# A change to a kernel

A Trainium2 kernel in Tile. Each change is traced through the code before it is run; then its result is given, and at the end why.

## The inputs

From the reference program:

~~~python
D_MODEL = 1024
BATCH = 1
SEQ = 512
DEPTH = 1
GRID_W = 64
CTX_LEN = 256
N_ADA = 6
HG_HEADS = 8
HG_DK = 128
HG_DV = 128
HG_CHUNK = 64
CONV_CH = 1024
CONV_K = 31
ATT_HEADS = 8
ATT_KV_HEADS = 4
ATT_GROUP = ATT_HEADS // ATT_KV_HEADS
HEAD_DIM = 128
ROPE_THETA = 10000.0
Q_BLOCK = 128
PEER_HEADS = 8
PEER_NKEYS = 128
PEER_EXPERTS = PEER_NKEYS * PEER_NKEYS
PEER_DQ = 256
PEER_TOPK = 16
PEER_BLOCK = 128
N_BRANCH = 3
EPS = 1e-6
ALPHA = (2 * DEPTH) ** 0.25
BETA = (8 * DEPTH) ** -0.25
IN_SPLITS = (
    ('hg_q', HG_HEADS * HG_DK),
    ('hg_f_fwd', HG_HEADS * HG_DK),
    ('hg_f_bwd', HG_HEADS * HG_DK),
    ('hg_i', HG_HEADS * HG_DV),
    ('hg_g', HG_HEADS * HG_DV),
    ('conv_glu', 2 * CONV_CH),
    ('att_q', ATT_HEADS * HEAD_DIM),
    ('att_k', ATT_KV_HEADS * HEAD_DIM),
    ('att_v', ATT_KV_HEADS * HEAD_DIM),
    ('merge_gate', N_BRANCH * D_MODEL),
)
IN_WIDTH = sum(w for _, w in IN_SPLITS)
_first_inputs = setup_inputs
~~~

The reference program's inputs, by name, type and shape:

~~~text
x: float32 [1, 512, 1024]
c: float32 [1, 1024]
ctx: float32 [1, 256, 1024]
c_ctx: float32 [1024]
w_ada: float32 [1, 1024, 6144]
b_ada: float32 [1, 6144]
w_in: float32 [1, 1024, 12288]
hg_lb_logits: float32 [1, 2, 1024]
hg_norm_g: float32 [1, 128]
w_hg_o: float32 [1, 1024, 1024]
conv_dw: float32 [1, 31, 1024]
conv_b: float32 [1, 1024]
conv_ln_g: float32 [1, 1024]
conv_ln_b: float32 [1, 1024]
w_conv_o: float32 [1, 1024, 1024]
att_qn_g: float32 [1, 128]
att_kn_g: float32 [1, 128]
w_att_o: float32 [1, 1024, 1024]
w_out: float32 [1, 1024, 1024]
ln1_g: float32 [1, 1024]
ln1_b: float32 [1, 1024]
peer_wq: float32 [1, 1024, 2048]
peer_k1: float32 [1, 128, 128]
peer_k2: float32 [1, 128, 128]
peer_u: float32 [1, 16384, 1024]
peer_v: float32 [1, 16384, 1024]
ln2_g: float32 [1, 1024]
ln2_b: float32 [1, 1024]
~~~

## The kernel

This version passes the check below. Parts that the changes do not touch are left out, as marked.

~~~python
from contextlib import ExitStack
from functools import partial
import numpy as np
import concourse.bass as bass
import concourse.tile as tile
from concourse import mybir
from concourse.masks import make_identity
F32 = mybir.dt.float32
F32R = mybir.dt.float32r
I32 = mybir.dt.int32
U32 = mybir.dt.uint32
U8 = mybir.dt.uint8
# ... lines 13 to 19 left out
T, TC, D, KT = 512, 256, 1024, 8
NB, NBC = T // 128, TC // 128
H = 8
# ... lines 23 to 26 left out
TINY = float(np.finfo(np.float32).tiny)
LEVELS = (1, 2, 4, 8, 16, 32, 64)
Z_Q, Z_FF, Z_FB, Z_I, Z_G, Z_CA, Z_CG, Z_AQ, Z_AK, Z_AV, Z_MG = 0, 8, 16, 24, 32, 40, 48, 56, 64, 68, 72
def host_layout(inp):
    f = np.float32
    a = {k: np.asarray(v) for k, v in inp.items()}
    def cols(w, n):
        w = w.reshape(KT, 128, w.shape[-1] // n, n)
        return np.ascontiguousarray(w.transpose(2, 1, 0, 3))
    def part(v):
        return np.ascontiguousarray(v.reshape(-1, 128).T)
    o = {}
    o['xT'] = np.ascontiguousarray(a['x'][0].T.reshape(KT, 128, T).transpose(1, 0, 2))
# ... lines 40 to 46 stand in the diff
    o['lbl'] = np.ascontiguousarray(a['hg_lb_logits'][0].reshape(2, H, 128).transpose(2, 0, 1))
    o['hg_g'] = np.ascontiguousarray(a['hg_norm_g'].T)
    for n in ('w_hg_o', 'w_conv_o', 'w_att_o'):
        o[n] = cols(a[n][0], 128)
    o['w_out'] = cols(a['w_out'][0], 512)
    o['ln1c'] = np.ascontiguousarray(np.stack([part(a['ln1_g'][0]), part(a['ln1_b'][0])], -1))
    o['dw'] = np.ascontiguousarray(a['conv_dw'][0].T.reshape(KT, 128, 31).transpose(1, 0, 2))
    o['cb'] = part(a['conv_b'][0])
    o['clg'] = part(a['conv_ln_g'][0])
    o['clb'] = part(a['conv_ln_b'][0])
    for n in ('att_qn_g', 'att_kn_g', 'ln1_g', 'ln1_b', 'ln2_g', 'ln2_b'):
        o[n] = np.ascontiguousarray(a[n])
    o['wq'] = cols(a['peer_wq'][0], 128)
    pu, pv = a['peer_u'][0].reshape(128, 128, KT, 128), a['peer_v'][0].reshape(128, 128, D)
    o['uT'] = np.ascontiguousarray(pu.transpose(0, 3, 2, 1)).reshape(128, 128, D)
    o['u'] = np.ascontiguousarray(a['peer_u'][0])
    o['v'] = np.ascontiguousarray(a['peer_v'][0])
    o['iota'] = np.broadcast_to(np.arange(128, dtype=f), (128, 128)).copy()
    o['k12T'] = np.ascontiguousarray(np.stack([a['peer_k1'][0].T, a['peer_k2'][0].T], 1))
    t = np.arange(T)
    row, col = (t // 64).astype(f), (t % 64).astype(f)
    inv = (10000.0 ** (-np.arange(32, dtype=f) / 32)).astype(f)
    ang = np.concatenate([row[:, None] * inv, col[:, None] * inv], -1).astype(f)
    cos = np.repeat(np.cos(ang), 2, -1).astype(f)
    sin = np.repeat(np.sin(ang), 2, -1).astype(f)
    sin[:, 0::2] *= -1
    o['cosT'] = np.ascontiguousarray(cos.T)
    o['sinT'] = np.ascontiguousarray(sin.T)
    d = np.arange(128)
    o['swap'] = (d[:, None] == (d ^ 1)[None]).astype(f)
    o['iotac'] = np.broadcast_to(np.repeat(np.arange(NCAND, dtype=f), TOPK), (128, NCAND * TOPK)).copy()
    s = np.arange(128)
# ... lines 79 to 81 left out
def body(tc, I, O):
    nc = tc.nc
    V, A, P, G = nc.vector, nc.scalar, nc.tensor, nc.gpsimd
# ... lines 85 to 87 left out
    def rowbc(src, n):
        return bass.AP(tensor=src.tensor, offset=src.offset, ap=[[0, 128], [1, n]])
    es = ExitStack()
    const = es.enter_context(tc.tile_pool(name="const", bufs=1))
    wes = ExitStack()
    wp = es.enter_context(tc.tile_pool(name="w", bufs=8))
# ... lines 94 to 101 left out
    def wload(src, subs=(V, V), raw=None):
        raw = wp.tile([128, KT, 128], F32, name="wraw", bufs=3) if raw is None else raw
        if src is not None:
            nc.sync.dma_start(raw, src)
        his, los = [], []
        for i in range(2):
            r = raw[:, 4 * i:4 * i + 4, :]
            hi = wp.tile([128, 4, 128], F32R, name="whi")
            A.activation(hi, r, AF.Copy)
            lo = wp.tile([128, 4, 128], F32R, name="wlo")
            subs[i].tensor_sub(lo, r, hi.bitcast(F32))
            his.append(hi)
            los.append(lo)
        return his, los
    def split(hi, lo, src):
        A.activation(hi, src, AF.Copy)
        V.tensor_sub(lo, src, hi.bitcast(F32))
    def mm3(out, l, r, first, last):
        (lh, ll), (rh, rl) = l, r
        P.matmul(out, ll, rh, start=first, stop=False)
        P.matmul(out, lh, rl, start=False, stop=False)
        P.matmul(out, lh, rh, start=False, stop=last)
# ... lines 124 to 126 left out
    def pspow(out, ps, mul, tmp):
        V.tensor_scalar(tmp, ps, mul, EPS, op0=ALU.mult, op1=ALU.add)
        G.tensor_tensor(out, tmp, mhalf[:, :tmp.shape[-1]], op=ALU.pow)
    mod = const.tile([128, 48, 2], F32, name="mod")
    silc = const.tile([128, KT, 2], F32, name="silc")
    bada = const.tile([128, 48], F32, name="bada")
    cc = const.tile([128, KT, 2], F32, name="cc")
    nc.scalar.dma_start(cc, I['cc'])
    nc.scalar.dma_start(bada, I['b_ada'])
    A.activation(silc, cc, AF.Sigmoid)
# ... lines 137 to 142 left out
    def ada_src(t, q_):
        return I['w_ada'][t, :, q_ * 2:q_ * 2 + 2, :].rearrange("p k (a e) -> p (k a) e", e=128)
    def ada(t, pool, row, rbufs, weights, fine=False):
        ps = pmm.tile([128, 512], F32, name="mm")
        for q_ in range(4):
            his, los = weights(q_)
            for i in range(2):
                k = q_ * 2 + i
                hi, lo = [x[i].rearrange("p k e -> p (k e)") for x in (his, los)]
                P.matmul(ps[:4, :], silp[:, k, :], hi, start=k == 0, stop=False)
                P.matmul(ps[:2, :], silp[:, k, 0:2], lo, start=False, stop=k == KT - 1)
            if q_ < 3 or fine:
                yield
        row = pool.tile([128, 512], F32, name=row, bufs=rbufs)
        V.tensor_copy(row[:4, :], ps[:4, :])
        yield
        pt = pmm.tile([128, 4, 2], F32, name="mm")
        for i in range(4):
            P.matmul(pt[:, i, :], row[:4, i * 128:(i + 1) * 128], comb[:4, :], start=True, stop=True)
        if fine:
            yield
        V.tensor_tensor(mod[:, 4 * t:4 * t + 4, :], pt, bada[:, 4 * t:4 * t + 4, None].to_broadcast([128, 4, 2]), op=ALU.add)
        yield
# ... lines 166 to 171 left out
    chl = [cx.tile([128, KT, TC], F32R, name=n) for n in ("ch", "cl")]
# ... lines 173 to 176 left out
    nc.scalar.dma_start(hgn, I['hg_g'])
    dw = cst.tile([128, KT, 31], F32, name="dw")
    nc.scalar.dma_start(dw, I['dw'])
    chan = {}
    for n in ('cb', 'clg', 'clb'):
        chan[n] = cst.tile([128, KT], F32, name=n)
        nc.scalar.dma_start(chan[n], I[n])
    hcs = ExitStack()
    hc = hcs.enter_context(tc.tile_pool(name="hc", bufs=1))
# ... lines 186 to 188 left out
    mixp = mx.enter_context(tc.tile_pool(name="mixp", bufs=KT + 1, side="right"))
    usum = mixp.tile([128, T], F32, name="mix")
    mix = [mixp.tile([128, T], F32, name="mix") for _ in range(KT)]
    hs = ExitStack()
    hp = hs.enter_context(tc.tile_pool(name="hp", bufs=2))
    psc = hs.enter_context(tc.tile_pool(name="psc", bufs=2, space=PSUM))
    pms = hs.enter_context(tc.tile_pool(name="pms", bufs=3, space=PSUM))
    ET = mybir.EngineType
    manual = {ET.PE, ET.DVE, ET.Activation, ET.Pool}
    order = ExitStack()
    order.enter_context(tc.manual_schedule(engines=manual))
    todo, ready = [], []
    TABLE = {'hg': 'w_hg_o', 'conv': 'w_conv_o', 'att': 'w_att_o'}
# ... lines 202 to 214 stand in the diff
                pass
    loaded = []
    def preload():
        raw = wp.tile([128, KT, 128], F32, name="wraw", bufs=3)
        nc.sync.dma_start(raw, source(*todo[len(loaded)])[0])
        loaded.append(raw)
    def fetch_next(n=3):
# ... lines 222 to 227 stand in the diff
        tag, t_ = ready.pop(0)
        assert tag == w, (tag, w)
        return t_
    for h in range(-1, H):
        n = h + 1
        if h >= 0:
            want(('in', Z_CG + h), ('in', Z_CA + h))
        if h > 0:
            want(('in', Z_G + h - 1))
        if n < H:
            want(*[('in', z + n) for z in ((Z_I, Z_FF, Z_FB, Z_Q) if n else (Z_Q, Z_I, Z_FF, Z_FB))])
    want(*[('in', Z_MG + j) for j in range(6)])
    want(('in', Z_G + H - 1), ('in', Z_MG + 6), ('in', Z_MG + 7))
    want(*[('hg', j) for j in range(KT)])
    for j in range(KT):
        want(('in', Z_MG + KT + j), ('conv', j))
    want(*[('in', z) for z in (Z_AK, Z_AQ, Z_AV, Z_AQ + 1)])
    queue = [(t, q_) for t in range(4) for q_ in range(4)]
    raws = []
    def fetch_raw(n):
        while queue and len(raws) < n:
            t, q_ = queue.pop(0)
            name = ("KS", "QP", "S", "KS", "QP", "S", "F")[(t * 4 + q_) % 7]
            raw = hp.tile([128, KT, 128], F32, name=name, bufs=1 if name == "F" else 2)
            nc.sync.dma_start(raw, ada_src(t, q_))
            raws.append(raw)
    def fetch_inputs(ks, *srcs):
        for src, dst, n in srcs:
            nc.sync.dma_start(dst[:, ks[0]:ks[-1] + 1, :n], I[src][:, ks[0]:ks[-1] + 1, :])
    def ada_weights(q_):
        fetch_raw(7)
        return wload(None, (V, V) if not queue and not raws[1:] else (V, G), raws.pop(0))
    def modulated(src, dst, hl, j, n, ks):
        for k in range(ks[0], ks[-1] + 2):
            if k in ks:
                xm = dst[:, k, :n]
                V.tensor_scalar(xm, xm, mod[:, 8 + k, j:j + 1], mod[:, k, j:j + 1], op0=ALU.mult, op1=ALU.add)
                A.activation(hl[0][:, k, :], xm, AF.Copy)
            if k - 1 in ks:
                E = G if n == T and k in (4, 7) else V
                E.tensor_sub(hl[1][:, k - 1, :], dst[:, k - 1, :n], hl[0][:, k - 1, :].bitcast(F32))
            yield
    first = [ada(t, hp, "sg", 2, ada_weights, True) for t in range(4)]
    def go(*gens):
        for g in gens:
            next(g, None)
# ... lines 274 to 285 left out
    def inputs(h):
        w = feed('in', Z_I + h)
        parts = []
        for x, n, step in SEG:
# ... lines 290 to 293 left out
            parts.append((iT, n))
            yield
        hd[h].V = []
        for iT, n in parts:
            pt = pms.tile([128, n, 128], F32, name="ms")
            for b in range(n):
                P.transpose(pt[:, b, :], iT[:, b * 128:(b + 1) * 128], ident)
            v = hp.tile([128, n, 128], F32, name=f"V{n}", bufs=2 if n == NB else 1)
            A.activation(v, pt, AF.Copy)
            hd[h].V.append(v)
            yield
    def gates(ps, h, d, f, k, n):
        s = hp.tile([128, T], F32, name="sg")
        A.activation(s[:, :n], ps, AF.Sigmoid)
        V.tensor_scalar(f, s[:, :n], omlb[:, d, h:h + 1], lb[:, d, h:h + 1], op0=ALU.mult, op1=ALU.add)
        V.tensor_scalar(f, f, TINY, None, op0=ALU.max)
        s = hp.tile([128, T], F32, name="sg")
        A.activation(s[:, :n], ps, AF.Sigmoid, scale=-1.0)
        V.tensor_scalar(k, s[:, :n], omlb[:, d, h:h + 1], None, op0=ALU.mult)
    def direction(h, d):
# ... lines 314 to 318 left out
        w = feed('in', (Z_FF, Z_FB)[d] + h)
        ps = pmm.tile([128, T], F32, name="mm")
        yield from product(ps[:, :TC], w, chl, 4)
        fc = hp.tile([128, TC], F32, name="fc", bufs=1)
        kc = hp.tile([128, TC], F32, name="kc", bufs=1)
        gates(ps[:, :TC], h, d, fc, kc, TC)
        sc = hp.tile([128, TC + 1], F32, name="scan", bufs=1)
        if d == 0:
            V.memset(sc[:, TC:TC + 1], 1.0)
            V.tensor_tensor_scan(ap3(sc, TC - 1, [-1, TC]), ap3(fc, TC - 1, [-1, TC]), ap3(fc, TC - 1, [-1, TC]),
                                 initial=1.0, op0=ALU.mult, op1=ALU.bypass)
            V.tensor_mul(kc, kc, sc[:, 1:])
        else:
            V.memset(sc[:, 0:1], 1.0)
            V.tensor_tensor_scan(sc[:, 1:], fc, fc, initial=1.0, op0=ALU.mult, op1=ALU.bypass)
            V.tensor_mul(kc, kc, sc[:, :TC])
        yield
        ps = pmm.tile([128, T], F32, name="mm")
        p_ = product(ps, w, xhl, 2)
        for _ in range(3):
            next(p_)
            yield
        pt = pms.tile([128, NBC, 128], F32, name="ms")
        for b in range(NBC):
            P.transpose(pt[:, b, :], kc[:, b * 128:(b + 1) * 128], ident)
# ... lines 344 to 346 left out
        yield from p_
# ... lines 348 to 350 left out
        for b in range(NBC):
            P.matmul(ps, kt[:, b, :], x_.V[1][:, b, :], start=b == 0, stop=b == NBC - 1)
        V.tensor_copy(x_.S[:, d, 0 if d == 0 else NB - 1, :], ps)
        yield
    def query(h):
        x_ = hd[h]
        w = feed('in', Z_Q + h)
# ... lines 358 to 360 left out
        A.activation(s, ps, AF.Sigmoid)
# ... lines 362 to 371 left out
    def diagonal(h):
# ... lines 373 to 375 left out
        for b in range(NB):
            P.matmul(ps[:, b, :], x_.KM[:, b * 128:(b + 1) * 128], x_.q[:, b * 128:(b + 1) * 128], start=True, stop=True)
# ... lines 378 to 383 left out
    def level(h, li):
        x_, w_ = hd[h], LEVELS[li]
        x_.ps = psc.tile([128, NB, 128], F32, name="sc")
        for b in range(NB):
            P.matmul(x_.ps[:, b, :], x_.KM[:, b * 128:(b + 1) * 128],
                     ap3(x_.QP, T + b * 128, [2 * w_, 64 // w_], [w_ - T, 2], [1, w_]), start=True, stop=True)
    def wider_keys(h, li):
# ... lines 391 to 393 left out
        V.tensor_tensor(o, o, ap3(x_.tot, 1, [n - 1, 2], [2, n // 2], [0, w_]), op=ALU.mult)
    def wider_queries(h, li):
# ... lines 396 to 398 left out
        V.tensor_tensor(o, o, ap3(x_.tot, 0, [n + 1, 2], [2, n // 2], [0, w_]), op=ALU.mult)
        nt = hp.tile([128, 2, n // 2], F32, name=f"tot{w_}", bufs=1)
        V.tensor_tensor(nt, ap3(x_.tot, 0, [n, 2], [2, n // 2]), ap3(x_.tot, 1, [n, 2], [2, n // 2]), op=ALU.mult)
        x_.tot = nt
        V.copy_predicated(x_.scT, masks[:, li:li + 1, :].to_broadcast([128, NB, 128]), x_.ps)
    def states(h):
# ... lines 405 to 407 left out
        for d in range(2):
            pt = pms.tile([128, 3, 128], F32, name="ms")
            for j in range(3):
                b = j + d
                P.transpose(pt[:, j, :], x_.KS[:, d, b * 128:(b + 1) * 128], ident)
# ... lines 413 to 415 left out
        for d in range(2):
            for b in range(3):
                P.matmul(ps[d][:, b, :], KT_[:, 3 * d + b, :], Vx[:, b + d, :], start=True, stop=True)
        for j in range(3):
            for d, b, nb in ((0, j, j + 1), (1, 3 - j, 2 - j)):
                V.scalar_tensor_tensor(x_.S[:, d, nb, :], x_.S[:, d, b, :], x_.tot[:, d, b:b + 1], ps[d][:, b - d, :],
                                       op0=ALU.mult, op1=ALU.add)
        yield
        x_.oT = pms.tile([128, NB, 128], F32, name="ms")
        for b in range(NB):
            P.matmul(x_.oT[:, b, :], Vx[:, b, :], x_.scT[:, b, :], start=True, stop=False)
            for d in range(2):
                P.matmul(x_.oT[:, b, :], x_.S[:, d, b, :], x_.QP[:, d, b * 128:(b + 1) * 128], start=False, stop=d == 1)
# ... lines 429 to 432 left out
        for b in range(NB):
            P.matmul(st[:, b:b + 1], sq[:, b * 128:(b + 1) * 128], ones, start=True, stop=True)
# ... lines 435 to 441 left out
        for b in range(NB):
            P.matmul(bc[:, b, :], rs[:, b:b + 1].to_broadcast([128, 128]), ident, start=True, stop=True)
        V.tensor_mul(og[:, h, :], s, bc)
        yield
    def out_gate(h):
        w = feed('in', Z_G + h)
# ... lines 448 to 450 left out
        A.activation(s, ps, AF.Sigmoid)
        V.scalar_tensor_tensor(s, ps, hgn, s, op0=ALU.mult, op1=ALU.mult)
        yield
    def conv(j):
        ps = pmm.tile([128, T], F32, name="mm")
        yield from product(ps, feed('in', Z_CG + j), xhl, 2)
        s = hp.tile([128, T], F32, name="sg")
        A.activation(s, ps, AF.Sigmoid)
        yield
        ps = pmm.tile([128, T], F32, name="mm")
        yield from product(ps, feed('in', Z_CA + j), xhl, 2)
# ... lines 462 to 468 left out
    def taps(j):
        up, acc = hd[j].up, u[:, j, :]
        V.tensor_scalar(acc, up[:, :T], dw[:, j, 0:1], chan['cb'][:, j:j + 1], op0=ALU.mult, op1=ALU.add)
        yield
        for i in range(1, 31):
            V.scalar_tensor_tensor(acc, up[:, i:i + T], dw[:, j, i:i + 1], acc, op0=ALU.mult, op1=ALU.add)
            yield
        if j:
            G.tensor_add(usum, usum if j > 1 else u[:, 0, :], acc)
        yield
    def merge_gate(j):
        w = feed('in', Z_MG + j)
        ps = pmm.tile([128, T], F32, name="mm")
        yield from product(ps, w, xhl, 2)
        A.activation(mix[j], ps, AF.Sigmoid)
        yield
    def norm():
        bc = pms.tile([128, T], F32, name="ms")
        P.matmul(bc, ones[:, 0:1].to_broadcast([128, 128]), usum, start=True, stop=True)
        qsum = hp.tile([128, T], F32, name="scT")
        last = None
        for j in range(KT):
            uj = u[:, j, :]
            V.scalar_tensor_tensor(uj, bc, -1.0 / D, uj, op0=ALU.mult, op1=ALU.add)
            sq = hp.tile([128, T], F32, name="KM")
            A.activation(sq, uj, AF.Square)
            if j:
                G.tensor_add(qsum, last, sq)
# ... lines 497 to 501 left out
        for b in range(NB):
            P.matmul(st[:, b:b + 1], qsum[:, b * 128:(b + 1) * 128], ones, start=True, stop=True)
        t1 = const.tile([128, NB], F32, name="lt")
        rs = const.tile([128, NB], F32, name="lrs")
        pspow(rs, st, 1.0 / D, t1)
        yield
        uhl.extend([mp.tile([128, KT, T], F32R, name="uhi"), hc.tile([128, KT, T], F32R, name="og")])
        bc = pst.tile([128, NB, 128], F32, name="bc")
        for b in range(NB):
            P.matmul(bc[:, b, :], rs[:, b:b + 1].to_broadcast([128, 128]), ident, start=True, stop=True)
# ... lines 512 to 514 left out
        for j in range(KT):
# ... lines 516 to 519 left out
            A.activation(s, uj, AF.Sigmoid, scale=chan['clg'][:, j:j + 1], bias=chan['clb'][:, j:j + 1])
            V.tensor_scalar(uj, uj, chan['clg'][:, j:j + 1], chan['clb'][:, j:j + 1], op0=ALU.mult, op1=ALU.add)
# ... lines 522 to 529 left out
    def slot(h, l, tp, pre=(), mid=(), late=()):
        go(*pre)
        fetch_next()
        if l:
            level(h, l - 1)
            wider_keys(h, l - 1)
            if l < len(LEVELS):
                keys_of(h, l)
        else:
            diagonal(h)
            keys_of(h, 0)
        go(*tp[:2])
        if l:
            wider_queries(h, l - 1)
        go(*mid)
        fetch_next()
        go(*tp[2:])
        go(*late)
        fetch_next()
# ... lines 549 to 551 left out
    nc.scalar.dma_start(lbl, I['lbl'])
    levels = hp.tile([128, 128], F32, name="fc", bufs=1)
    nc.scalar.dma_start(levels, I['level'])
# ... lines 555 to 566 left out
    fetch_inputs(range(KT), ('cT', u, TC))
    preload()
    next(first[3])
    ip, f_, b_, q_ = inputs(0), direction(0, 0), direction(0, 1), query(0)
# ... lines 571 to 573 left out
    V.tensor_scalar(mod[:, 8:12, :], mod[:, 8:12, :], 1.0, None, op0=ALU.add)
    go(first[3], xm, xm, first[3])
    V.tensor_scalar(mod[:, 12:16, :], mod[:, 12:16, :], 1.0, None, op0=ALU.add)
    go(xm, q_, xm, xm, q_, xm, xm, q_, xm, xm)
# ... lines 578 to 583 left out
    V.tensor_scalar(omlb, lb, -1.0, 1.0, op0=ALU.mult, op1=ALU.add)
    for i in range(7):
        G.tensor_scalar(masks[:, i, :], levels, i + 1.0, None, op0=ALU.is_equal)
    fetch_next()
    go(q_)
    run(modulated('cT', u, chl, 1, TC, range(KT)))
    for _ in range(3):
        fetch_next()
    for x in [ip] * 6 + [f_, ip, f_, ip] + [f_] * 5 + [b_, f_] + [b_] * 7 + [q_]:
        go(x)
        fetch_next()
    LOWS['in'] = (G, G)
    tp = iter(())
    none = iter(())
    for h in range(H):
# ... lines 599 to 601 left out
        slot(h, 0, [tp] * 5, (st, cv, cv), (st, cv), (cv,))
        go(*[tp] * 32)
        slot(h, 1, [], (), (cv, cv, st), (cv, cv))
        tp = taps(h)
        slot(h, 2, ([] if h else [cv]) + [tp] * 4, (), (gp, gp, st), (gp, gp))
        if n < H:
            ip, f_, b_, q_ = inputs(n), direction(n, 0), direction(n, 1), query(n)
            slot(h, 3, [tp] * 5, (), (ip, ip), (st, ip, ip))
            slot(h, 4, [tp] * 5, (), (ip, ip), (f_, ip, f_, ip))
            slot(h, 5, [tp] * 5, (), (f_, f_), (f_, f_, f_))
            slot(h, 6, [tp] * 4, (), (b_, f_, b_), (b_, b_))
            slot(h, 7, [tp] * 4, (), (b_, b_, b_), (q_, q_, b_, q_, q_, q_))
        else:
            m_ = chain([merge_gate(j) for j in range(KT)])
            for l in range(3, 8):
                slot(h, l, [tp] * 6, (), (m_, m_), ((st,) if l == 3 else ()) + (m_, m_))
    st, gp = states(H - 1), out_gate(H - 1)
    ln = norm()
    go(st, m_)
    fetch_next()
    go(m_, st, ln, m_)
    fetch_next()
    go(m_, ln, st, gp, gp)
    fetch_next()
    go(ln, gp, gp, st, m_, m_)
    fetch_next()
    go(m_, m_, st)
    fetch_next()
    go(m_, ln)
    run(m_)
# ... lines 632 to 634 left out
    mp = ms.enter_context(tc.tile_pool(name="mp", bufs=1))
# ... lines 636 to 640 left out
    for j in range(KT):
        ps = pmm.tile([128, T], F32, name="mm")
        p_ = product(ps, feed('hg', j), ohl, 4)
        next(p_)
        fetch_next()
        go(ln)
        go(p_)
# ... lines 648 to 650 left out
    run(ln)
    for j in range(KT):
        ps = pmm.tile([128, T], F32, name="mm")
        p_ = product(ps, feed('in', Z_MG + KT + j), xhl, 4)
        go(p_)
        fetch_next()
        go(p_)
        s = mp.tile([128, T], F32, name="ms", bufs=2)
        A.activation(s, ps, AF.Sigmoid)
        ps = pmm.tile([128, T], F32, name="mm")
        p_ = product(ps, feed('conv', j), uhl, 4)
        go(p_)
        fetch_next()
        go(p_)
        fetch_next()
        V.tensor_mul(s, ps, s)
        G.tensor_add(mix[j], mix[j], s)
# ... lines 668 to 672 left out
    oat = oats.enter_context(tc.tile_pool(name="oat", bufs=1)).tile([128, H, T], F32, name="oat")
    ats = ExitStack()
    pmm = ats.enter_context(tc.tile_pool(name="pmm", bufs=2, space=PSUM))
    ap_ = ats.enter_context(tc.tile_pool(name="ap", bufs=2))
    pss = ats.enter_context(tc.tile_pool(name="pss", bufs=2, space=PSUM))
    ppt = ats.enter_context(tc.tile_pool(name="ppt", bufs=2, space=PSUM))
    cosT = ap_.tile([128, T], F32, name="cosT", bufs=1)
    sinT = ap_.tile([128, T], F32, name="sinT", bufs=1)
    swap = ap_.tile([128, 128], F32, name="swap", bufs=1)
    qng = ap_.tile([128, 2], F32, name="qng", bufs=1)
    for t_, n in ((cosT, 'cosT'), (sinT, 'sinT'), (swap, 'swap')):
        nc.scalar.dma_start(t_, I[n])
    nc.scalar.dma_start(qng[:, 0:1], I['att_qn_g'].rearrange("o d -> d o"))
    nc.scalar.dma_start(qng[:, 1:2], I['att_kn_g'].rearrange("o d -> d o"))
    identr = ap_.tile([128, 128], F32R, name="identr", bufs=1)
    V.tensor_copy(identr, ident)
    SC = 128 ** -0.5
    def square(ps, n):
        sq = ap_.tile([128, T], F32, name="asq", bufs=3)
        A.activation(sq[:, :n * 128], ps[:, :n * 128], AF.Square)
        return sq
    def stat(*sqs):
        st = pmm.tile([128, 8], F32, name="mm")
        i = 0
        for sq, n in sqs:
            for b in range(n):
                P.matmul(st[:, i:i + 1], sq[:, b * 128:(b + 1) * 128], ones, start=True, stop=True)
                i += 1
        t1 = ap_.tile([128, 8], F32, name="at", bufs=2)
        rs = ap_.tile([128, 8], F32, name="ars", bufs=5)
        pspow(rs[:, :i], st[:, :i], 1.0 / 128, t1[:, :i])
        return rs
    def rope(out, zg):
        rot = pmm.tile([128, T], F32, name="mm")
        P.matmul(rot, swap, zg, start=True, stop=True)
        r = ap_.tile([128, T], F32, name="asq", bufs=3)
        V.tensor_mul(r, rot, sinT)
        V.tensor_mul(out, zg, cosT)
        V.tensor_add(out, out, r)
    def bcast1(cols, n):
        bc = pmm.tile([128, NB, 128], F32, name="mm")
        for b in range(n):
# ... lines 715 to 727 stand in the diff
    SEG = ((xhl, NB, 0), (chl, NBC, NB))
    def key(g):
        kT = kTs[g] = [ap_.tile([128, T + TC], F32R, name=n) for n in ("kh", "kl")]
        w = feed('in', Z_AK + g)
        zs = []
        for x, n, o_ in SEG:
            ps = pmm.tile([128, T], F32, name="mm")
            for k in range(KT):
                mm3(ps[:, :n * 128], [a[k // 4][:, k % 4, :] for a in w], [a[:, k, :] for a in x], k == 0, k == KT - 1)
                if k == 3 and n == NB:
                    yield
            zg = ap_.tile([128, T], F32, name="zg", bufs=3)
            A.activation(zg[:, :n * 128], ps[:, :n * 128], AF.Copy, scale=qng[:, 1:2])
            zs.append((zg, square(ps, n)))
# ... lines 742 to 744 left out
        for (x, n, o_), (zg, sq) in zip(SEG, zs):
            k_ = ap_.tile([128, T], F32, name="qT", bufs=2)[:, :n * 128]
            if n == NB:
                rope(k_, zg)
                V.tensor_mul(k_, k_, bcast1(rs[:, :NB], n))
            else:
                V.tensor_mul(k_, zg[:, :n * 128], bcast1(rs[:, NB:], n)[:, :n * 128])
            sl = slice(o_ * 128, (o_ + n) * 128)
            split(kT[0][:, sl], kT[1][:, sl], k_)
            yield
    def value(g):
        Va = Vas[g] = [ap_.tile([128, NS, 128], F32R, name=n) for n in ("vh", "vl")]
        w = feed('in', Z_AV + g)
        vs = []
        for x, n, o_ in SEG:
# ... lines 760 to 764 left out
            vT = ap_.tile([128, T], F32, name="zg", bufs=3)
            A.activation(vT[:, :n * 128], ps[:, :n * 128], AF.Copy)
            vs.append(vT)
            yield
        for (x, n, o_), vT in zip(SEG, vs):
            pt = pmm.tile([128, NB, 128], F32, name="mm")
            for b in range(n):
                P.transpose(pt[:, b, :], vT[:, b * 128:(b + 1) * 128], ident)
# ... lines 773 to 775 left out
    def query(h):
        w = feed('in', Z_AQ + h)
# ... lines 778 to 782 left out
        zg = ap_.tile([128, T], F32, name="zg", bufs=3)
        A.activation(zg, ps, AF.Copy, scale=qng[:, 0:1])
        sq = square(ps, NB)
        yield
        qt = ap_.tile([128, T], F32, name="qT", bufs=2)
# ... lines 788 to 791 left out
        V.tensor_scalar(rs[:, :NB], rs[:, :NB], SC, None, op0=ALU.mult)
        qs[h][0] = rs
        yield
    def begin(h):
        split(qT[0], qT[1], qs[h][1])
    pb, sb = {}, {}
    def scores(h, b):
        S = sb[b] = pss.tile([128, T + TC], F32, name="S")
        for sl in (slice(0, T), slice(T, T + TC)):
            mm3(S[:, sl], [t_[:, b * 128:(b + 1) * 128] for t_ in qT], [t_[:, sl] for t_ in kTs[h // 2]], True, True)
    def softmax(h, b):
        rs = qs[h][0]
        S = sb.pop(b)
        m = ap_.tile([128, 1], F32, name="smax")
        V.tensor_reduce(m, S, axis=AX.X, op=ALU.max)
        V.tensor_scalar(m, m, rs[:, b:b + 1], -1.0, op0=ALU.mult, op1=ALU.mult)
        p_ = ap_.tile([128, T + TC], F32, name="P")
        sm = ap_.tile([128, 1], F32, name="ssum")
        A.activation(p_, S, AF.Exp, scale=rs[:, b:b + 1], bias=m, accum_out=sm)
        pb[b] = p_, sm
    def norm(h, b):
        p_, sm = pb[b]
        V.reciprocal(sm, sm)
        V.tensor_scalar(p_, p_, sm, None, op0=ALU.mult)
    def turn(b):
        p_ = pb.pop(b)[0]
        for q_ in range(2):
            pt = ppt.tile([128, 3, 128], F32, name="pt")
            for j in range(3):
                c = q_ * 3 + j
                P.transpose(pt[:, j, :], p_[:, c * 128:(c + 1) * 128], ident)
            o_ = [t_[:, q_ * 3:q_ * 3 + 3, b * 128:(b + 1) * 128] for t_ in PT]
            split(o_[0], o_[1], pt)
    def out(h):
# ... lines 826 to 828 left out
        A.activation(oat[:, h, :], ps, AF.Copy)
    def slot(n, early=(), late=(), mid=(), pre=()):
        h, b = divmod(n, NB)
        norm(h, b)
        if n + 1 < NB * H:
            softmax(*divmod(n + 1, NB))
        go(*pre)
        if n + 2 < NB * H:
            scores(*divmod(n + 2, NB))
        fetch_next()
        if b == 0 and h:
            out(h - 1)
        go(*early)
        fetch_next()
        go(*mid)
        turn(b)
        go(*late)
        fetch_next()
# ... lines 847 to 854 stand in the diff
    go(k_, k_, k_)
    fetch_next()
    go(qa, k_, qa, k_, qa, k_, qa)
    fetch_next()
    go(v_, qa, v_, qa)
    begin(0)
    go(v_)
    fetch_next()
    scores(0, 0)
    go(v_, qb, v_)
    softmax(0, 0)
    scores(0, 1)
    go(qb)
    sg = []
    def mgate(j):
        w = feed('in', Z_MG + 16 + j)
        ps = pmm.tile([128, T], F32, name="mm")
        for k in range(KT):
            mm3(ps, [a[k // 4][:, k % 4, :] for a in w], [a[:, k, :] for a in xhl], k == 0, k == KT - 1)
            if k % 2 and k < KT - 1:
                yield
        s = ap_.tile([128, T], F32, name=("zg", "qT", "asq")[j % 3 if j < 6 else (0, 2)[j - 6]], bufs=(3, 2, 3)[j % 3 if j < 6 else (0, 2)[j - 6]])
        A.activation(s, ps, AF.Sigmoid)
        sg.append(s)
        yield
# ... lines 880 to 914 stand in the diff
             []]
    def mix_parts(j):
        mixhl[1].append(mixp.tile([128, T], F32R, name="mix"))
        split(mixhl[0][j], mixhl[1][j], mix[j])
    def wout(i):
        raw = wp.tile([128, KT, 128], F32, name="wraw", bufs=3)[:].rearrange("p (a b) e -> p a (b e)", a=2)
        k = 2 * (i % 4)
        nc.sync.dma_start(raw, I['w_out'][i // 4, :, k:k + 2, :])
        hi, lo = wo[i // 4]
        A.activation(hi[:, k:k + 2, :], raw, AF.Copy)
        for a, eng in ((0, V), (1, G)):
            eng.tensor_sub(lo[:, k + a, :], raw[:, a, :], hi[:, k + a, :].bitcast(F32))
    out(H - 1)
    fetch_next()
    fetch_next()
    PT = [ap_.tile([128, NS, T], F32R, name=n, bufs=1) for n in ("PTh", "PTl")]
    for h in range(2, H):
        for i in range(2):
# ... lines 933 to 941 stand in the diff
        for k in range(KT):
            mm3(ps, [a[k // 4][:, k % 4, :] for a in w], [a[k] for a in ohl], k == 0, k == KT - 1)
            if k % 2 == 1:
                fetch_next()
        V.tensor_mul(sg[j], ps, sg[j])
# ... lines 947 to 953 stand in the diff
    pmm = wes.enter_context(tc.tile_pool(name="pmm", bufs=3, space=PSUM))
    pus = ExitStack()
    pu = pus.enter_context(tc.tile_pool(name="pu", bufs=1, space=PSUM))
    ops = ExitStack()
    op = ops.enter_context(tc.tile_pool(name="op", bufs=2))
    x1 = op.tile([128, NB, D], F32, name="x1", bufs=1)
    ptr = ops.enter_context(tc.tile_pool(name="ptr", bufs=3, space=PSUM))
    x1d = tc.dram_tile([NB, 128, D], F32, name="x1d")
    lnc = op.tile([128, KT, 2], F32, name="lnc", bufs=1)
    g1 = op.tile([128, D], F32, name="g1", bufs=1)
    wo.append([op.tile([128, KT, T], F32R, name=n, bufs=1) for n in ("woh", "wol")])
    BLOCKS = (1, 2, 3, 0)
    nc.sync.dma_start(lnc, I['ln1c'])
    for b in BLOCKS:
        nc.sync.dma_start(x1[:, b, :], I['x'][b])
    for q_ in range(2):
        ps = pmm.tile([128, NB, 128], F32, name="mm")
        for i in range(4):
            P.matmul(ps[:, i, :], mod[:, 16 + q_ * 4 + i, 0:1].to_broadcast([128, 128]), ident, start=True, stop=True)
# ... lines 973 to 979 stand in the diff
    bst = {b: op.tile([128, 2, 6], F32, name=f"bst{b}", bufs=1) for b in BLOCKS}
    def project(h_, b):
        ps = pmm.tile([128, T], F32, name="mm")
        for k in range(KT):
            mm3(ps, [a[k][:, b * 128:(b + 1) * 128] for a in mixhl], [a[:, k, :] for a in wo[h_]], k == 0, k == KT - 1)
        t_ = op.tile([128, T], F32, name="t")
        sl = slice(h_ * 512, h_ * 512 + 512)
        V.tensor_mul(t_, ps, g1[:, sl])
        V.scalar_tensor_tensor(x1[:, b, sl], x1[:, b, sl], ALPHA, t_, op0=ALU.mult, op1=ALU.add)
        V.bn_stats(bst[b][:, h_, :], x1[:, b, sl])
    moms = {}
    def moments1(b):
        mv = op.tile([128, 2], F32, name="bmv")
        V.bn_aggr(mv, bst[b])
        V.tensor_scalar(mv[:, 0:1], mv[:, 0:1], -1.0, None, op0=ALU.mult)
        rs = moms[b] = op.tile([128, 2], F32, name="brs")
        pspow(rs[:, 0:1], mv[:, 1:2], 1.0, mv[:, 1:2])
        G.tensor_mul(rs[:, 1:2], rs[:, 0:1], mv[:, 0:1])
    def normalise(b):
        xb = x1[:, b, :]
        rs = moms[b]
        A.activation(xb, xb, AF.Identity, scale=rs[:, 0:1], bias=rs[:, 1:2])
        nc.scalar.dma_start(x1d[b], xb)
    def turn1(b):
        xb = x1[:, b, :]
        pts = []
        for q_ in range(2):
            pt = ptr.tile([128, NB, 128], F32, name="pt")
            for i in range(4):
                j = q_ * 4 + i
                P.transpose(pt[:, i, :], xb[:, j * 128:(j + 1) * 128], ident)
            pts.append(pt)
        return pts
    def modulate(b, pts):
        tfs = []
        for q_, pt in enumerate(pts):
            tf = op.tile([128, 4, 128], F32, name="tf", bufs=4)
            for i in range(4):
                j = q_ * 4 + i
                if q_ or b == 3:
                    A.activation(tf[:, i, :], pt[:, i, :], AF.Identity, scale=gs[:, j:j + 1], bias=bs[:, j:j + 1])
                else:
                    V.tensor_scalar(tf[:, i, :], pt[:, i, :], gs[:, j:j + 1], bs[:, j:j + 1], op0=ALU.mult, op1=ALU.add)
            tfs.append(tf)
        return tfs
    def parts1(b, tfs):
        for q_, tf in enumerate(tfs):
            sl = (slice(None), slice(q_ * 4, q_ * 4 + 4), slice(b * 128, b * 128 + 128))
            split(thl[0][sl], thl[1][sl], tf)
    def turn_back(tfs):
        for q_, tf in enumerate(tfs):
            pt = ptr.tile([128, NB, 128], F32, name="pt")
            for i in range(4):
                P.transpose(pt[:, i, :], tf[:, i, :], ident)
            A.activation(ttok[:, q_ * 512:(q_ + 1) * 512], pt, AF.Copy)
    for i, b in enumerate(BLOCKS):
# ... lines 1036 to 1042 stand in the diff
            pts = turn1(BLOCKS[i - 1])
        moments1(b)
        if i:
            tfs = modulate(BLOCKS[i - 1], pts)
        normalise(b)
        if i:
            parts1(BLOCKS[i - 1], tfs)
# ... lines 1050 to 1062 stand in the diff
    mx.close()
    x1p = es1.enter_context(tc.tile_pool(name="x1p", bufs=1, side="right"))
# ... lines 1065 to 1084 stand in the diff
    NT = 128
    TD = T - 128
    GT = 8
    GB = 32
    GN = 8
    RB = 6
    NA = 36
    NU = 71
    AHEAD = (1, 2, 3, 3, 3, 3, 3, 1)
    thd = [t_[:, :, 128:] for t_ in thl]
    NEG = -3.0e38
    gap = es1.enter_context(tc.tile_pool(name="gap", bufs=1, side="right"))
# ... lines 1097 to 1107 left out
    nc.sync.dma_start(keys, I['k12T'])
    iraw = tk.tile([128, 128], F32, name="iraw", bufs=1)
    nc.sync.dma_start(iraw, I['iota'])
    iotaf = tk.tile([128, NCAND, TOPK], F32, name="eq", bufs=4)
    nc.sync.dma_start(iotaf, I['iotac'].rearrange("p (c k) -> p c k", k=TOPK))
    iotac = tk.tile([128, NCAND, TOPK], BF16, name="iotac", bufs=1)
    vrows = I['v'].rearrange("(a b) d -> a b d", b=128)
    def fetch(item):
        kind, i = item
        src = {'q': I['wq'], 'u': I['uT'], 'v': None}[kind]
        src = vrows[i] if kind == 'v' else src[i]
        if kind != 'q':
            src = src.rearrange("p (k e) -> p k e", e=128)
        UV[item] = wload(src, SUBS[kind])
# ... lines 1122 to 1130 left out
    SUBS = {'q': (G, G), 'u': (G, G)}
# ... lines 1132 to 1137 left out
    def next_item(pool, name):
# ... lines 1139 to 1152 left out
        if kind == 'q':
            def scores():
                sc = psk.tile([128, NB, 128], F32, name="sk")
                for b in range(NB):
                    P.matmul(sc[:, b, :], qT[:, b * 128:(b + 1) * 128], keys[:, i % 2, :], start=True, stop=True)
                score[i] = sc
            late.append(scores)
# ... lines 1160 to 1167 left out
    def pick(h, b, eb, pay):
        eq = tk.tile([128, NCAND, TOPK], F32, name="eq", bufs=4)
        G.tensor_tensor(eq, eb, pay[:, b, :, None].to_broadcast([128, NCAND, TOPK]), op=ALU.mult)
        return h, b, eq
    def total(h, b, eq):
        if b % 2:
            V.tensor_reduce(exf[:, b, h, :], eq[:].rearrange("p c k -> p k c"), axis=AX.X, op=ALU.add)
        else:
            for k in range(TOPK):
                ej = tk.tile([128, NCAND], F32, name="ej")
                A.activation(ej, eq[:, :, k], AF.Copy, accum_out=exf[:, b, h, k:k + 1])
# ... lines 1179 to 1185 left out
    def best(a_, i_, src, wk):
        R = range(NB)
        for b in R:
            V.max(a_[:, b, :8], src[:, b, :])
        for b in R:
            V.max_index(i_[:, b, :8], a_[:, b, :8], src[:, b, :])
        for b in R:
            V.match_replace(out=wk[:, b, :], in_to_replace=a_[:, b, :8], in_values=src[:, b, :], imm_value=NEG)
        for b in R:
            V.max(a_[:, b, 8:], wk[:, b, :])
        for b in R:
            V.max_index(i_[:, b, 8:], a_[:, b, 8:], wk[:, b, :])
# ... lines 1198 to 1201 left out
    for h in range(H):
# ... lines 1203 to 1213 left out
        V.tensor_scalar(ii[:, 0], ii[:, 0], 128.0, None, op0=ALU.mult)
# ... lines 1215 to 1217 left out
        for i0, i1, n in ((0, 1, 16), (1, 2, 8), (2, 3, 5), (3, 4, 4), (4, 5, 3), (5, 8, 2), (8, 16, 1)):
            m = i1 - i0
            for dst, src, eng in ((cand, vv, V), (pay, ii, G)):
                eng.tensor_tensor(ap3(dst, off, [NCAND, NB], [n, m], [1, n]),
                                  ap3(src, i0, [TOPK, NB], [1, m], [0, n]),
                                  ap3(src, NB * TOPK, [TOPK, NB], [0, m], [1, n]), op=ALU.add)
# ... lines 1224 to 1240 left out
    V.tensor_reduce(sm, gat, axis=AX.X, op=ALU.add)
    V.reciprocal(sm, sm)
    V.tensor_tensor(gat, gat, sm[:, :, :, None].to_broadcast([128, NB, H, TOPK]), op=ALU.mult)
# ... lines 1244 to 1260 left out
    for b in range(1, NB):
        pt = psk.tile([128, 3, 128], F32, name="sk")
        for i in range(2):
            P.transpose(pt[:, i, :], ef[:, i, b - 1, :], ident)
        P.transpose(pt[:, 2, :], gat[:, b].rearrange("p h k -> p (h k)"), ident)
# ... lines 1266 to 1268 left out
        V.tensor_scalar(gr, pt[:, 2, :], GS, None, op0=ALU.mult)
# ... lines 1270 to 1275 left out
    gp = ges.enter_context(tc.tile_pool(name="gp", bufs=2))
# ... lines 1277 to 1279 left out
    steps = TD // GT
    def onehots(j):
# ... lines 1282 to 1288 left out
        V.tensor_tensor(o3, o2[:, None].to_broadcast([128, 2, NT, GT]),
                        gslot[:, :, None, t1:t1 + GT].to_broadcast([128, 2, NT, GT]), op=ALU.mult)
        return o1, o3
    staged = []
    def gate_products(j, o1, o3):
        t0 = j * GT % GB
        if t0 == 0:
            staged.append(gp.tile([128, NT, GB], F32, name="gs"))
        ps = pg.tile([128, GT, NT], F32, name="pg")
        for i in range(GT):
            for q_ in range(2):
                P.matmul(ps[:, i, :], o3[:, q_, :, i], o1[:, i, :], start=q_ == 0, stop=q_ == 1)
        A.activation(staged[-1][:, :, t0:t0 + GT], ps.rearrange("p t i -> p i t"), AF.Copy, scale=1.0 / GS)
        if t0 + GT == GB:
            nc.scalar.dma_start(gd[:, j * GT // GB], staged[-1])
    def parts():
        while pos[1] < len(items):
# ... lines 1306 to 1316 left out
            else:
                a_ = gap.tile([128, TD], F32, name="a", bufs=3)
                A.activation(a_, ps[:, :TD], AF.Gelu_apprx_tanh)
                nc.scalar.dma_start(ad[i2 - NA], a_)
            yield
    run = parts()
    made = onehots(0)
    RUN = 4 * (len(items) - pos[1] - 4)
    for j in range(steps):
        new = onehots(j + 1) if j + 1 < steps else None
        for _ in range((j + 1) * RUN // steps - j * RUN // steps):
            next(run, None)
# ... lines 1329 to 1342 left out
    def halves(i2, a_):
        names = ("raw", "raw") if i2 >= NT - 2 else ("ph", "pl")
        ph[i2] = [pp.tile([128, TD], F32R, name=n, bufs=RB if n == "raw" else 2) for n in names]
        split(ph[i2][0], ph[i2][1], a_)
    def weigh(n, a_):
        v_ = a_.rearrange("p (b t) -> p b t", t=GB)
# ... lines 1349 to 1365 left out
    def row(n):
        if n < 2 * NS_:
            r = pp.tile([128, D], F32, name="raw", bufs=RB)
# ... lines 1369 to 1374 left out
    def gather_step():
# ... lines 1376 to 1378 left out
        if n < NS_:
            V.tensor_tensor_reduce(out=r, in0=r, in1=ttok, scale=1.0, scalar=0.0, op0=ALU.mult, op1=ALU.add,
                                   accum_out=act[:, s_:s_ + 1])
# ... lines 1382 to 1399 left out
    todo = []
# ... lines 1401 to 1403 left out
    def first(n, left):
        a_ = gap.tile([128, TD], F32, name="a", bufs=3)
# ... lines 1406 to 1445 left out
        V.scalar_tensor_tensor(xb, xb, ALPHA, y, op0=ALU.mult, op1=ALU.add)
# ... lines 1447 to 1468 left out
    for i in range(NT - LAST):
# ... lines 1470 to 1472 left out
        if NU <= n:
            fetch(('u', n + 1))
            left = 10
            a_ = first(n, left)
# ... lines 1477 to 1526 left out
def kernel(**inputs):
# ... lines 1528 to 1530 left out
    arrays, I = {}, {}
    for name, a in host_layout(inputs).items():
        arrays[f"in_{name}_dram"] = a
        I[name] = nc.dram_tensor(f"in_{name}_dram", a.shape, mybir.dt.from_np(a.dtype), kind="ExternalInput").ap()
# ... lines 1535 to 1539 left out
~~~

## The check

Each version is built for the chip and then run in the instruction-level simulator with its race detector on. The run must end, and the outputs must be finite and agree with the reference within bounds. A version can fail by a data race, a semaphore race, a deadlock, NaN or inf, wrong values, a read of memory that it has not written, or a refusal by the build. The simulator fills memory that was never written with NaN and refuses most reads of bytes that still belong to an earlier tile. Tile gives a tile its slot at its first write; tiles of one tag take their slots in the order in which the code first writes them, while other ready work may be reordered; a deadlock over slots is found when the kernel is built.

## Change 1, to the kernel above

~~~diff
--- before.py
+++ after.py
@@ -40,7 +40,9 @@
     o['cT'] = np.ascontiguousarray(a['ctx'][0].T.reshape(KT, 128, TC).transpose(1, 0, 2))
     o['x'] = np.ascontiguousarray(a['x'][0].reshape(NB, 128, D))
     o['cc'] = np.ascontiguousarray(np.stack([a['c'][0].reshape(KT, 128).T, a['c_ctx'].reshape(KT, 128).T], -1))
-    o['w_ada'] = cols(a['w_ada'][0], 512)
+    o['w_ada'] = cols(a['w_ada'][0][:, :2 * D], 512)
+    o['w_adaT'] = np.ascontiguousarray(a['w_ada'][0][:, 2 * D:].T).reshape(32, 128, D)
+    o['c_row'] = np.ascontiguousarray(a['c'])
     o['b_ada'] = part(a['b_ada'][0])
     o['b_row'] = np.ascontiguousarray(a['b_ada'])
     o['w_in'] = cols(a['w_in'][0], 128)
@@ -202,13 +204,13 @@
     LOWS = {'in': (V, G), 'hg': (V, G), 'conv': (V, G), 'att': (V, V)}
     def source(kind, *i):
         if kind == 'ada':
-            return ada_src(*i), (V, V) if i[0] > 9 else (V, G)
+            return I['w_adaT'][i[0]].rearrange("p (k e) -> p k e", e=128), None
         if kind == 'u':
             return I['uT'][i[0]].rearrange("p (k e) -> p k e", e=128), (V, G)
         return I[TABLE.get(kind, 'w_in')][i[0]], LOWS[kind]
     def want(*ws):
         for w in ws:
-            todo.extend([w] if w[0] != 'ada' or len(w) == 3 else [w + (q_,) for q_ in range(4)])
+            todo.append(w)
     def run(*gens):
         for g in gens:
             for _ in g:
@@ -222,6 +224,11 @@
         if todo and len(ready) < n:
             w = todo.pop(0)
             src, subs = source(*w)
+            if w[0] == 'ada':
+                raw = wp.tile([128, KT, 128], F32, name="wraw", bufs=3)
+                nc.sync.dma_start(raw, src)
+                ready.append((w, raw))
+                return
             ready.append((w, wload(None, subs, loaded.pop(0)) if loaded else wload(src, subs)))
     def feed(*w):
         fetch_next(1)
@@ -715,13 +722,15 @@
             P.matmul(bc[:, b, :], cols[:, b:b + 1].to_broadcast([128, 128]), ident, start=True, stop=True)
         return bc[:].rearrange("p b t -> p (b t)")
     NS = NB + NBC
+    steps = [a for j in range(32) for a in ((j,) if j % 4 < 3 else (j, None))]
     for g in range(3):
-        want(('ada', 4 + g), *[('in', z) for z in (Z_AK + g + 1, Z_AQ + 2 * g + 2, Z_AV + g + 1, Z_AQ + 2 * g + 3)])
+        for n, z in ((3, Z_AK + g + 1), (2, Z_AQ + 2 * g + 2), (3, Z_AV + g + 1), (1, Z_AQ + 2 * g + 3), (1, None)):
+            want(*[('ada', a) for a in steps[:n] if a is not None])
+            del steps[:n]
+            if z is not None:
+                want(('in', z))
     mg = [('in', Z_MG + 16 + j) for j in range(KT)]
-    want(('ada', 7), *mg[:4], ('ada', 8, 0), mg[4], ('ada', 8, 1), mg[5], ('ada', 8, 2), mg[6], ('ada', 8, 3), mg[7])
-    for q_ in range(4):
-        want(*[x for x in (('att', 2 * q_), ('ada', 9, q_), ('att', 2 * q_ + 1))])
-    want(('ada', 10), ('u', 0), ('ada', 11))
+    want(*[('ada', a) for a in steps if a is not None], *mg, *[('att', j) for j in range(KT)], ('u', 0))
     kTs, Vas = {}, {}
     qT = [ap_.tile([128, T], F32R, name=n, bufs=1) for n in ("qh", "ql")]
     PT = [ap_.tile([128, NS, T], F32R, name=n, bufs=1) for n in ("PTh", "PTl")]
@@ -847,8 +856,23 @@
     def do(f, *x):
         f(*x)
         yield
-    def adas(t, pool, row, n):
-        return ada(t, pool, row, n, lambda q_: feed('ada', t, q_))
+    silb = oat[:, 6:8, :].rearrange("p a t -> p (a t)")
+    nc.scalar.dma_start(silb, rowbc(I['c_row'], D))
+    for i in range(2):
+        sgb = ap_.tile([128, T + TC], F32, name="P")[:, :T]
+        A.activation(sgb, silb[:, i * T:i * T + T], AF.Sigmoid)
+        V.tensor_mul(silb[:, i * T:i * T + T], silb[:, i * T:i * T + T], sgb)
+    def adas():
+        for j in range(32):
+            raw = feed('ada', j)[:].rearrange("p k e -> p (k e)")
+            V.tensor_tensor_reduce(out=raw, in0=raw, in1=silb, scale=1.0, scalar=0.0, op0=ALU.mult, op1=ALU.add,
+                                   accum_out=mod[:, 16 + j, 0:1])
+            yield
+            if j % 4 == 3:
+                m = mod[:, 13 + j:17 + j, 0]
+                V.tensor_add(m, m, bada[:, 13 + j:17 + j])
+                yield
+    a_ = adas()
     for _ in range(3):
         fetch_next()
     k_, qa, v_, qb = key(0), query(0), value(0), query(1)
@@ -880,35 +904,30 @@
     ohl = ([None] * KT, [None] * KT)
     for g in range(4):
         n = 8 * g
-        a_ = adas(4 + g, ap_, "asq", 3)
-        slot(n, (), (qb, qb, v_))
-        slot(n + 1, (qb, a_), (qb, a_), (do(begin, 2 * g + 1),))
         if g == 3:
+            slot(n, (a_, a_), (qb, qb, v_, a_), (), (a_, a_))
+            slot(n + 1, (qb, a_, a_), (qb, a_), (do(begin, 2 * g + 1),), (a_, a_))
             m_ = chain([mgate(j) for j in range(KT)])
             for h in range(2):
                 for i, nm in ((0, "kh"), (1, "kl")) if h == 0 else ((0, "vh"), (1, "vl")):
                     t_ = ap_.tile([128, T + TC] if h == 0 else [128, NS, 128], F32R, name=nm)
                     ohl[i][h] = t_[:, :T] if h == 0 else t_[:, :NB, :].rearrange("p n e -> p (n e)")
-            slot(n + 2, (m_, m_), (m_, m_), (), (a_, a_))
-            slot(n + 3, (m_, m_), (m_, m_), (), (a_, m_))
-            a_ = adas(8, ap_, "asq", 3)
-            slot(n + 4, (m_, m_), (m_, m_, a_), (), (m_, m_))
-            slot(n + 5, (a_, m_, m_), (m_, m_), (), (m_, m_))
-            slot(n + 6, (m_, m_), (m_, m_), (), (a_, m_, m_))
-            slot(n + 7, (m_, m_), (m_, m_, a_), (), (a_, m_, m_))
+            for l in range(2, 8):
+                slot(n + l, (m_, m_, m_), (m_, m_), (), (m_,) if l % 2 else ())
             for h in range(2):
                 split(ohl[0][h], ohl[1][h], oat[:, h, :])
-            run(a_, m_)
+            run(m_)
             break
+        slot(n, (), (qb, qb, v_), (), (a_,))
+        slot(n + 1, (qb,), (qb,), (do(begin, 2 * g + 1),), (a_,))
         k_, qa, v_ = key(g + 1), query(2 * g + 2), value(g + 1)
-        slot(n + 2, (k_, a_), (k_,), (), (a_, a_))
-        slot(n + 3, (k_,), (qa, qa))
-        slot(n + 4, (), (qa, qa), (), (k_,))
-        slot(n + 5, (qa, k_), (qa, v_), (do(begin, 2 * g + 2),), (k_,))
+        slot(n + 2, (k_,), (k_,), (), (a_,))
+        slot(n + 3, (a_, k_), (qa, qa), (), (a_,))
+        slot(n + 4, (a_,), (qa, qa), (), (a_, k_))
+        slot(n + 5, (qa, k_), (qa, v_), (do(begin, 2 * g + 2),), (a_, k_))
         qb = query(2 * g + 3)
-        slot(n + 6, (v_,), (qb,), (), (v_,))
-        slot(n + 7, (qb, v_))
-    a_ = adas(9, ap_, "asq", 3)
+        slot(n + 6, (v_,), (qb,), (), (a_, v_))
+        slot(n + 7, (qb, v_), (), (), (a_,))
     wo = [[xp.tile([128, KT, T], F32R, name=n) for n in ("xh", "xl")]]
     mh = [cx.tile([128, KT, TC], F32R, name=n) for n in ("ch", "cl")]
     mixhl = [[mh[k // 4][:, 2 * (k % 4):2 * (k % 4) + 2, :].rearrange("p a b -> p (a b)") for k in range(KT)],
@@ -933,9 +952,7 @@
             ohl[i][h] = PT[i][:, h - 2, :]
         split(ohl[0][h], ohl[1][h], oat[:, h, :])
     for j in range(KT):
-        if j % 2:
-            go(a_)
-        else:
+        if j % 2 == 0:
             wout(j // 2)
         w = feed('att', j)
         ps = pss.tile([128, T + TC], F32, name="S")[:, :T]
@@ -947,7 +964,6 @@
         G.tensor_add(mix[j], mix[j], sg[j])
         if j:
             mix_parts(j - 1)
-    go(a_)
     mix_parts(KT - 1)
     ats.close()
     oats.close()
@@ -973,7 +989,7 @@
         A.activation(g1[:, q_ * 512:(q_ + 1) * 512], ps.rearrange("p a b -> p (a b)"), AF.Copy)
     gs = op.tile([128, KT], F32, name="gs", bufs=1)
     bs = op.tile([128, KT], F32, name="bs", bufs=1)
-    V.tensor_scalar(mod[:, 32:40, :], mod[:, 32:40, :], 1.0, None, op0=ALU.add)
+    V.tensor_scalar(mod[:, 32:40, 0], mod[:, 32:40, 0], 1.0, None, op0=ALU.add)
     V.tensor_mul(gs, lnc[:, :, 0], mod[:, 32:40, 0])
     V.tensor_mul(bs, lnc[:, :, 1], mod[:, 32:40, 0])
     V.tensor_add(bs, bs, mod[:, 24:32, 0])
@@ -1036,7 +1052,6 @@
         wout(4 + i)
         project(0, b)
     thl = [xp.tile([128, KT, T], F32R, name=n) for n in ("xh", "xl")]
-    a_, n_ = adas(10, op, "t", 2), adas(11, op, "t", 2)
     for i, b in enumerate(BLOCKS[:3]):
         project(1, b)
         if i:
@@ -1050,13 +1065,10 @@
         fetch_next(4)
     project(1, 0)
     pts = turn1(3)
-    go(a_)
     moments1(0)
     tfs = modulate(3, pts)
     fetch_next(4)
-    go(a_, a_)
     parts1(3, tfs)
-    go(a_)
     normalise(0)
     for _ in range(3):
         fetch_next(4)
@@ -1065,20 +1077,16 @@
     ttok = x1p.tile([128, D], F32, name="ttok")
     us = pu.tile([128, T], F32, name="pu")[:, :T - 128]
     p_ = product(us, feed('u', 0), [t_[:, :, 128:] for t_ in thl], 4)
-    go(p_, a_)
+    go(p_)
     pts = turn1(0)
     go(p_)
     tfs = modulate(0, pts)
     parts1(0, tfs)
     UV = {}
-    go(n_, n_)
     UV['q', 0] = wload(I['wq'][0], (V, G))
-    go(n_)
     fetch_next(4)
     turn_back(tfs)
-    go(n_)
     UV['q', 1] = wload(I['wq'][1], (V, G))
-    go(n_)
     ops.close()
     cxs.close()
     NS_ = H * TOPK
~~~

### Trace

1. Hunks in order.
- Host: `w_ada` keeps 2048 columns; new `w_adaT` [32,128,1024] and `c_row` [1,1024].
- `source`/`want`: ada source is one row block, subs `None`; `want` appends.
- `fetch_next`: ada branch loads tag `wraw` (3 slots) only.
- Want lists: `steps` replaces ada quarters.
- `silb` lives in `oat[:, 6:8, :]`; `sgb` uses tag `P`; new `adas()` writes `mod[:, 16+j, 0]`.
- Slot schedule rewritten; later `a_`, `n_` calls deleted; `mod[:, 32:40, 0]` replaces both columns.

2. Host shapes. 6·1024 = 6144 columns, and 6144−2048 = 4096 = 32·128. Row p of block j is column 2048+128j+p, which is modulation block 16+j, partition p. `cols(..., 512)` of 2048 columns gives 4 blocks; `first` uses t in 0..3 and `ada_src` asks for no more. The bias from `part` is [128,48], block on the free axis, so it matches `mod`'s numbering.

3. Is `silb` silu(c) on every partition? `rowbc(I['c_row'], D)` is [[0,128],[1,1024]], a repeated source, which the Trainium skill's DMA page permits. The destination is 2·512 = 1024 contiguous floats. The loop multiplies c by sigmoid(c) for halves 0:512 and 512:1024. Each `sgb` has shape [128,768], the same as softmax's `P`, sliced to 512 and fully written before it is read. The two rotate through the two `P` slots, and their last reads are emitted before `softmax(0, 0)`. This gives silu.

4. Does attention output overwrite `silb` while it is needed? `out(h - 1)` runs in slot n when b==0: `out(6)` in slot 28, `out(7)` after slot 31. Counts of `a_` for g<3: slots n, n+1, n+2 take 1 each, n+3 takes 2 (pre, early), n+4 takes 2, and n+5, n+6, n+7 take 1 each; total 10. For g=3, slot 24 takes pre 2 + early 2 + late 1 = 5, slot 25 the same. Sum 30+10 = 40. The generator yields 32 reductions + 8 bias adds = 40. The last bias add comes in slot 25, late. `silb` is finished three slots before `out(6)`, and heads 0..5 write other slices. The write after read on heads 6 and 7 is a tracked tile dependency.

5. Does `assert tag == w` hold? `steps` is 0,1,2,3,None,4,..., 40 entries, and matches the generator's pieces one for one. g=0: slots 0,1,2 pre consume 3 (ada 0,1,2), then early `k_` feeds AK+1: list n=3. Slot 3 pre (ada 3) and early (None), then late `qa` feeds AQ+2: n=2. Slot 4 pre, early, slot 5 pre (ada 4,5,6), then late `v_` feeds AV+1: n=3. Slot 6 pre (ada 7), late `qb` feeds AQ+3: n=1. Slot 7 pre (None): n=1. g=1 starts at ada 8 and repeats; g=2 starts at ada 16. g=3 has ten entries left, ada 24..31 with two None, consumed in slots 24 and 25 before `mgate` first feeds in slot 26. Then `*mg`, `att` 0..7 and `('u', 0)` follow in use order. No mismatch.

6. Can the raw ring deadlock? An ada `raw` stays live until its reduction. `fetch_next(3)` adds only when `len(ready)` ≤ 2, so at most two pending ada raws are live when a third `wraw` is requested; a popped one has its reduction emitted in the same generator step, and an 'in' raw has its copies and subtractions emitted in `wload`. Worst case: ready = [ada0, ada1], new 'in' takes slot 3. With ready = [ada0, ada1, ada2], ada3 is requested only after ada0's reduction. Every wait points backwards in program order. `wout` uses the tag only after ada 31 is gone.

7. Hi/lo rings hold 8 tiles, two per item, so four items. Could fewer ada items raise the live count? A holder plus 3 ready entries makes 4 items, 8 tiles. In the `mgate` chain one generator ends before the next feeds; `att` holds one with fetches to 3 ready. In the g loop `k_` has had three steps before `qa` feeds, `qa` five or more before `v_` feeds, `v_` three before `qb` feeds. The product lines inside query and value are left out, but these k/q/v step orders are unchanged from the previous schedule, and ready is capped at 3 as before. No new live item arises.

8. The new instruction: `V.tensor_tensor_reduce(out=raw, in0=raw, in1=silb, ...)`. All operands are F32 SBUF starting at partition 0, so the two-input quadrant hazard of the Trainium skill's VectorE page is absent. Shapes are [128,1024] each. The in-place form is elementwise at identical addresses. `accum_out` is [128,1] in `mod`. `scalar=0.0` starts the sum at zero.

9. Bias adds: j=3 gives `mod[:, 16:20, 0]` and `bada[:, 16:20]`; j=31 gives 44:48. The same-engine read after write of the accumulator is one the skill's VectorE page warns needs a semaphore; these are traced tile accesses, so the dependency is emitted.

10. Column 1 of blocks 16..47 is now never written. Readers: g1 reads `mod[:, 16+..., 0:1]`; `gs` and `bs` read column 0 of 32:40 and 24:32; the in-place +1 now names column 0 only, so NaN is not read there. The reader of blocks 40..47 lies in lines left out; printed lines show none using column 1.

11. Does freeing the schedule upset `mgate` tiles? Its 32 yields: slots 26..31 give 5·6+3 = 33 calls, the last of which ends it. Tag counts: `zg` j=0,3,6 (3), `qT` j=1,4 (2), `asq` j=2,5,7 (3), each equal to its bufs. The query's last tiles were consumed by `begin(7)` and the last `qb` step in slot 25, before any `mgate` tile; the old ada rows on `asq` are gone.

12. Tail: deleted `go(a_)` calls leave no printed reference to an undefined name; `op` tag `t` is used only by `project`. Rebinding `steps` later as `TD // GT` comes after the list's last use. `mod` is complete before `g1` is built.

13. The forecast is a pass. The riskiest new access is `silb` inside `oat[:, 6:8, :]`; the 40th `a_` step in slot 25, before `out(h - 1)` writes head 6 in slot 28, closes it. Residual doubt: the unseen reader of blocks 40..47, and fp32 accumulation feeding the expert selection.

Verdict before the run: it passes the check (chance of passing: 84 in 100).

### Result

The version passed the check. It also gave the right result on a Trainium2 chip.

## Why change 1 passed

A near version read memory that it had not written, or went out of bounds:

~~~text
RuntimeError: Attempt to read data for sbuf tensor mod_73 (id: 9) accessed memory that's partially uninitialized
~~~

From that version to this one:

~~~diff
--- before.py
+++ after.py
@@ -990,5 +990,5 @@
     gs = op.tile([128, KT], F32, name="gs", bufs=1)
     bs = op.tile([128, KT], F32, name="bs", bufs=1)
-    V.tensor_scalar(mod[:, 32:40, :], mod[:, 32:40, :], 1.0, None, op0=ALU.add)
+    V.tensor_scalar(mod[:, 32:40, 0], mod[:, 32:40, 0], 1.0, None, op0=ALU.add)
     V.tensor_mul(gs, lnc[:, :, 0], mod[:, 32:40, 0])
     V.tensor_mul(bs, lnc[:, :, 1], mod[:, 32:40, 0])
~~~

The riskiest point is column 1 of `mod`. The old `ada` wrote both columns through `mod[:, 4 * t:4 * t + 4, :]`. The new `adas` writes only `accum_out=mod[:, 16 + j, 0:1]`, and its bias add also names column 0, so column 1 of blocks 16 to 47 has no printed writer. The +1 on blocks 32 to 39 now names `mod[:, 32:40, 0]`. The printed uses by `g1`, `gs` and `bs` take column 0 too.

The near version kept `mod[:, 32:40, :]` there, reading eight column-1 elements per partition that nothing had written. Its message names `mod_73` as "partially uninitialized", and the two versions differ only in that line. The deciding rule is the checker's, shown by the message: a VectorE read of unwritten SBUF bytes is refused.

The other risk is `silb`, which lies in heads 6 and 7 of `oat`. The three g<3 rounds give 30 steps and slots 24 and 25 give 10, so all 40 finish before `out(6)` is issued in slot 28. Tile's tracking orders the write after those reads.

The trace in hindsight. The forecast was right. Step 10 decided it: it followed the missing writer of column 1 to the +1 and found column 0 named there, which is exactly the near version's fault. Step 4 closed the `silb` overlap; its 40 steps recount correctly.



Step 10's unseen reader of blocks 40 to 47 rested on left-out lines; the clean run settles that it reads no unwritten bytes. Step 7 rested on left-out product lines and on `chain`, whose body is not printed; the successful build settles that no slot cycle arose. The doubt about fp32 accumulation and expert selection is settled for the tested inputs, in the simulator and on the chip.

To carry over. When a change makes a producer write only one column of a shared tile, list every later access of that tile, in-place updates included, and check that each names only the written column.
